# A change to a kernel

A Trainium2 kernel in Tile. Each change is traced through the code before it is run; then its result is given, and at the end why.

## The inputs

From the reference program:

~~~python
D_MODEL = 1024
BATCH = 1
SEQ = 512
DEPTH = 2
N_META = 16
CHUNK = 64
EPS = 1e-6
HG_HEADS = 4
HG_DIM = 128
HG_WIDTH = HG_HEADS * HG_DIM
RET_HEADS = 4
RET_DK = 32
RET_DV = 64
RET_QK_WIDTH = RET_HEADS * RET_DK
RET_V_WIDTH = RET_HEADS * RET_DV
ROPE_BASE = 10000.0
LRU_WIDTH = 256
LRU_BLOCKS = 4
LRU_BLOCK = LRU_WIDTH // LRU_BLOCKS
LRU_CONV = 4
LRU_C = 8.0
D_MIX = HG_WIDTH + RET_V_WIDTH + LRU_WIDTH
IN_SIZES = (HG_WIDTH, HG_WIDTH, HG_WIDTH, HG_WIDTH,
            RET_QK_WIDTH, RET_QK_WIDTH, RET_V_WIDTH, RET_V_WIDTH,
            LRU_WIDTH, LRU_WIDTH)
IN_COLS = sum(IN_SIZES)
IN_SPLITS = tuple(int(s) for s in np.cumsum(IN_SIZES)[:-1])
D_FF = 2816
FFN_CONV = 3
N_MIXERS = 2
N_ATTN_LAYERS = (DEPTH + 1) // 2
N_GMLP_LAYERS = DEPTH // 2
DIFF_HEADS = 8
DIFF_HEAD_DIM = D_MODEL // DIFF_HEADS // 2
DIFF_V_DIM = 2 * DIFF_HEAD_DIM
DIFF_QK_WIDTH = DIFF_HEADS * 2 * DIFF_HEAD_DIM
DIFF_V_WIDTH = DIFF_HEADS * DIFF_V_DIM
Q_BLOCK = 128
GMLP_GROUPS = 8
def setup_inputs(seed=0):
    out = dict(first_inputs(seed))
    for name, value in second_inputs(seed + 1).items():
        if name != "x":
            out[name + "_2"] = value
    return out
def setup_inputs(seed=0):
    import zlib
    import numpy as np
    out = dict(_drawn_inputs(seed))
    spreads = {}
    factors = {'lru_gate_a_b': 6.231, 'lru_gate_i_b': 4.59}
    for name, (base, spread) in spreads.items():
        noise = np.random.default_rng([zlib.crc32(name.encode()), seed]).standard_normal(out[name].shape)
        drawn = base * np.exp(spread * noise) if base else spread * noise
        out[name] = __import__('jax').numpy.asarray(drawn.astype(out[name].dtype))
    for name, factor in factors.items():
        out[name] = (out[name] * factor).astype(out[name].dtype)
    return out
~~~

## The kernel

This version passes the check below. Parts that the changes do not touch are left out, as marked.

~~~python
import math
from contextlib import ExitStack
import numpy as np
import concourse.bass as bass
import concourse.tile as tile
from concourse import mybir
F32 = mybir.dt.float32
F32R = mybir.dt.float32r
AF = mybir.ActivationFunctionType
ALU = mybir.AluOpType
AX = mybir.AxisListType
PSUM = bass.MemoryType.PSUM
P = 128
D = 1024
KD = D // P
T1 = 528
T2 = 512
NMETA = 16
FF = 2816
KF = FF // P
DEPTH = 2
EPS = 1e-6
LNEPS = 1e-5
FGROUPS = ((0, 6), (6, 14), (14, 22))
LEVELS = (32, 16, 8, 4, 2, 1)
TP = 576
LAM0 = 0.8 - 0.6 * math.exp(-0.3 * 0)
TABLES = {
# ... lines 29 to 32 left out
def _w1_order():
    order = []
    for h in range(4):
        order += [("f", h, 4 + h), ("q", h, h), ("v", h, 8 + h)]
    order += [("lx", 0, 22), ("lx", 1, 23), ("rq", 0, 16), ("rk", 0, 17), ("rv", 0, 18), ("rv", 1, 19)]
    order += [("hg", h, 12 + h) for h in range(4)]
    order += [("ly", 0, 24), ("ly", 1, 25), ("rg", 0, 20), ("rg", 1, 21)]
    return order
W1_ORDER = _w1_order()
_COLS = {}
# ... lines 43 to 57 left out
NCOLS = _layout_cols()
class WStream:
    RAW = 3
    SPLIT = 4
    HALF = 4 * P
    def __init__(self, nc, pool):
        self.nc, self.pool = nc, pool
        self.items, self.halves = [], []
        self.raw, self.sp = {}, {}
        self.n_dma = self.n_split = self.i = 0
    def add(self, key, ap):
        n = ap.shape[1]
        for a in range(0, n, self.HALF):
            self.halves.append((len(self.items), a, min(n, a + self.HALF)))
        self.items.append((key, ap, len(self.halves)))
    def _dma(self, upto):
        while self.n_dma < min(upto, len(self.items)):
            ap = self.items[self.n_dma][1]
            t = self.pool.tile([P, 2 * self.HALF], F32, tag="raw", name="wraw", bufs=self.RAW)
            self.nc.sync.dma_start(t[:, 0:ap.shape[1]], ap)
            self.raw[self.n_dma] = t
            self.n_dma += 1
    def prime(self):
        self._dma(self.RAW)
    def _split(self, upto):
        while self.n_split < min(upto, len(self.halves)):
            u, a, b = self.halves[self.n_split]
            self._dma(u + self.RAW)
            t, n = self.raw[u], b - a
            hi = self.pool.tile([P, self.HALF], F32R, tag="hi", name="whi", bufs=self.SPLIT)
            lo = self.pool.tile([P, self.HALF], F32R, tag="lo", name="wlo", bufs=self.SPLIT)
            self.nc.scalar.activation(out=hi[:, 0:n], in_=t[:, a:b], func=AF.Copy)
            self.nc.vector.tensor_tensor(lo[:, 0:n], t[:, a:b], hi[:, 0:n].bitcast(F32), ALU.subtract)
            self.sp[self.n_split] = (hi, lo, n // P)
            self.n_split += 1
    def get(self, key):
        u = self.halves[self.i][0]
        k, _, end = self.items[u]
        assert k == key, (k, key)
        while self.i < end:
            i = self.i
            self.i += 1
            self._split(i + self.SPLIT - 1)
            yield self.sp.pop(i)
class Model:
    def __init__(self, tc, io, stop=None):
        assert set(self.MERGE) == set(range(KD))
        self.tc, self.nc, self.io, self.stop = tc, tc.nc, io, stop
        self.pending_norm = None
        self.budget = 0.0
        self.table, self.table_load, self.table_users = None, None, []
    def col(self, name, j=0):
        c, n = _COLS[name]
        assert j < n
        return self.cols[:, c + j:c + j + 1]
    def tt(self, out, a, b, op):
        self.nc.vector.tensor_tensor(out, a, b, op)
    def ts(self, out, a, s1, op0, s2=None, op1=None):
        if op1 is None:
            self.nc.vector.tensor_scalar(out=out, in0=a, scalar1=s1, scalar2=None, op0=op0)
        else:
            self.nc.vector.tensor_scalar(out=out, in0=a, scalar1=s1, scalar2=s2, op0=op0, op1=op1)
    def stt(self, out, a, s, b, op0, op1):
        self.nc.vector.scalar_tensor_tensor(out=out, in0=a, scalar=s, in1=b, op0=op0, op1=op1)
    def after(self, later, earlier):
        self.tc.add_manual_dep(
            later.ins, earlier.ins.name,
            mybir.DependencyInfo(mybir.DependencyClass.NoSync, mybir.DependencyReason.DATA), reason="activation tables")
    def act(self, out, a, f, **k):
        want = TABLES.get(f)
        if want is not None and want != self.table:
            load = self.nc.scalar.preload_act_table_set(want)
            for i in self.table_users:
                self.after(load, i)
            self.table, self.table_load, self.table_users = want, load, []
        i = self.nc.scalar.activation(out=out, in_=a, func=f, **k)
        if want is not None:
            self.after(i, self.table_load)
            self.table_users.append(i)
    def mm(self, out, lhsT, rhs, start=True, stop=True, **k):
        self.nc.tensor.matmul(out, lhsT, rhs, start=start, stop=stop, **k)
    def split_scaled(self, src, gcol, hi, lo):
        self.act(hi, src, AF.Copy, scale=gcol)
        self.stt(lo, src, gcol, hi.bitcast(F32), ALU.mult, ALU.subtract)
    def split(self, src, hi, lo):
        self.act(hi, src, AF.Copy)
        self.tt(lo, src, hi.bitcast(F32), ALU.subtract)
    def unit(self, key, x):
        ps = self.new_g()
        parts = self.parts(ps)
        k, last = 0, self.ws.items[self.ws.halves[self.ws.i][0]][1].shape[1] // P - 1
        for hi, lo, n in self.ws.get(key):
            for j in range(n):
                wh, wl = hi[:, j * P:(j + 1) * P], lo[:, j * P:(j + 1) * P]
                xh, xl = x(k)
                for ww, xx, a, b in ((wh, xh, k == 0, False), (wh, xl, False, False), (wl, xh, False, k == last)):
                    for o, c in parts:
                        self.mm(o, ww, xx[:, c], start=a, stop=b)
                k += 1
            if self.budget and k <= last:
                self.advance(self.budget)
        if self.pending_norm is not None:
            f, self.pending_norm = self.pending_norm, None
            f()
        return ps
    def new_g(self):
        if self.T == T1:
            return self.psum.tile([P, 2, 512], F32, tag="g", name="g", bufs=2)
        return self.psum.tile([P, 512], F32, tag="g", name="g", bufs=4)
    def new_s(self):
        return self.psum.tile([P, 512], F32, tag="s", name="s", bufs=4)
    def hv(self, k):
        return self.h[k][:, T1 - self.T:T1]
    def parts(self, ps):
        if self.T == T1:
            return [(ps[:, 0, 0:264], slice(0, 264)), (ps[:, 1, 0:264], slice(264, 528))]
        return [(ps[:, :], slice(0, 512))]
    def pv(self, ps):
        if self.T == T1:
            return ps[:, :, 0:264]
        return ps[:, :]
    def tv(self, t, n0=0):
        v = t[:, n0:n0 + self.T]
        if self.T == T1:
            return v.rearrange("p (a b) -> p a b", a=2)
        return v
    def xg(self, k):
        return self.xhi[k], self.xlo[k]
    def prep(self, k, gname):
        T = self.T
        self.split_scaled(self.hv(k), self.col(gname, k), self.xhi[k][:, 0:T], self.xlo[k][:, 0:T])
        sq = self.np.tile([P, T1], F32, tag="sq", name="sq", bufs=1)
        if k == 0:
            self.act(self.ssq[:, 0:T], self.hv(k), AF.Square)
        else:
            self.act(sq[:, 0:T], self.hv(k), AF.Square)
            self.tt(self.ssq[:, 0:T], self.ssq[:, 0:T], sq[:, 0:T], ALU.add)
    def finish_norm(self):
        T = self.T
        if T == T1:
            pss = [self.new_s(), self.new_s()]
            parts = [(pss[0][:, 0:264], slice(0, 264)), (pss[1][:, 0:264], slice(264, 528))]
        else:
            pss = [self.new_s()]
            parts = [(pss[0][:, 0:512], slice(0, 512))]
        for o, c in parts:
            self.mm(o, self.ones_d, self.ssq[:, c])
        self.rsqrt_parts(self.rstd, parts, self.eps, EPS)
    def rsqrt_parts(self, out, parts, epscol, eps):
        n = max(c.stop for _, c in parts)
        w = self.np.tile([P, T1], F32, tag="nw", name="nw", bufs=1)
        x = self.np.tile([P, T1], F32, tag="nx", name="nx", bufs=1)
        for o, c in parts:
            self.act(out[:, c], o, AF.Ln, bias=epscol)
            self.ts(x[:, c], o, eps, ALU.add, -0.5, ALU.mult)
        self.act(out[:, 0:n], out[:, 0:n], AF.Exp, scale=-0.5)
        self.tt(w[:, 0:n], out[:, 0:n], out[:, 0:n], ALU.mult)
        self.tt(w[:, 0:n], w[:, 0:n], x[:, 0:n], ALU.mult)
        self.stt(out[:, 0:n], w[:, 0:n], 1.5, out[:, 0:n], ALU.add, ALU.mult)
    def units(self):
        io = self.io
        ws = self.ws
# ... lines 220 to 225 left out
        for l in range(DEPTH):
            self.ffn_units((1, l, 1), io["w2a_up"][l], io["w2a_down"][l])
            if l == 0:
                for h in range(8):
                    for n, kind in enumerate("qkv"):
                        ws.add((1, l, kind, h), io["wa_in"][n * 8 + h])
# ... lines 232 to 243 left out
    def ffn_seq(self):
        seq = []
        for gi, (a, b) in enumerate(FGROUPS):
            for n, f in enumerate(range(a, b)):
                seq.append(("up", f))
                if gi and n == 1:
                    seq.append(("down", gi - 1))
        seq.append(("down", len(FGROUPS) - 1))
        return seq
    def ffn_units(self, key, up, down):
        ws = self.ws
        for what, n in self.ffn_seq():
            if what == "up":
                ws.add(key + ("gate", n), up[n])
                ws.add(key + ("val", n), up[KF + n])
            else:
                a, b = FGROUPS[n]
                for m in range(KD):
                    ws.add(key + ("down", n, m), down[m][:, a * P:b * P])
    def run(self):
        tc, nc, io = self.tc, self.nc, self.io
        with ExitStack() as ctx:
            cp = ctx.enter_context(tc.tile_pool(name="const", bufs=1))
            hp = ctx.enter_context(tc.tile_pool(name="h", bufs=1))
            wp = ctx.enter_context(tc.tile_pool(name="w", bufs=1))
            self.np = ctx.enter_context(tc.tile_pool(name="norm", bufs=1))
            self.h = [hp.tile([P, T1], F32, name=f"h{k}") for k in range(KD)]
            self.xhi = [hp.tile([P, T1], F32R, name=f"xhi{k}") for k in range(KD)]
            self.xlo = [hp.tile([P, T1], F32R, name=f"xlo{k}") for k in range(KD)]
            self.ssq = hp.tile([P, T1], F32, name="ssq")
            self.rstd = hp.tile([P, T1], F32, name="rstd")
            self.cols = cp.tile([P, NCOLS], F32, name="cols")
            self.eps = cp.tile([P, 1], F32, name="eps")
            self.lneps = cp.tile([P, 1], F32, name="lneps")
            self.ones_d = cp.tile([P, P], F32, name="ones_d")
            self.ones_h = cp.tile([P, P], F32, name="ones_h")
            self.ones_b = cp.tile([P, P], F32, name="ones_b")
            self.ident = cp.tile([P, P], F32, name="ident")
            self.perm = cp.tile([P, P], F32, name="perm")
            self.tri = cp.tile([P, P], F32, name="tri")
            self.neg = cp.tile([P, P], F32, name="neg")
# ... lines 285 to 299 left out
            with tc.tile_pool(name="ps1", bufs=1, space=PSUM, reuse_waits="tile") as self.psum:
# ... lines 301 to 304 left out
            with tc.tile_pool(name="ps2", bufs=1, space=PSUM, reuse_waits="tile") as self.psum:
                self.block2()
    def dump(self):
        for k in range(KD):
            self.nc.sync.dma_start(self.io["dbg"][k][:, 0:self.T], self.hv(k))
    def phase(self, n):
        if self.stop == n:
            self.dump()
            return True
        return False
# ... lines 315 to 317 left out
        self.pending_norm = self.finish_norm
# ... lines 319 to 333 left out
    def ffn1(self, l):
        tc, nc = self.tc, self.nc
        nextg = f"norm_mix_g{l + 1}" if l + 1 < DEPTH else None
        with tc.tile_pool(name="ffn1", bufs=1, reuse_waits="tile") as fp:
            u = {}
            for kind in ("gate", "val"):
                for b in range(2):
                    u[kind, b] = fp.tile([P, 2 + T1], F32, name=f"u{kind}{b}")
                    nc.gpsimd.memset(u[kind, b][:, 0:2], 0.0)
            ghi, glo = {}, {}
            def conv(kind, f, ps):
                t = u[kind, f % 2]
                j = f + (KF if kind == "val" else 0)
                self.tt(self.tv(t, 2), self.pv(ps), self.tv(self.rstd), ALU.mult)
                y = fp.tile([P, T1], F32, tag="y" + kind, name="y", bufs=2)
                cw = f"ffn_conv_w{l}"
                self.act(y, t[:, 2:2 + T1], AF.Identity, scale=self.col(cw, 2 * 44 + j), bias=self.col(f"ffn_conv_b{l}", j))
                self.stt(y, t[:, 1:1 + T1], self.col(cw, 44 + j), y, ALU.mult, ALU.add)
                self.stt(y, t[:, 0:T1], self.col(cw, j), y, ALU.mult, ALU.add)
                return y
            for what, n in self.ffn_seq():
                if what == "up":
# ... lines 356 to 359 left out
                    ghi[n] = fp.tile([P, T1], F32R, tag="ghi", name="ghi", bufs=10)
                    glo[n] = fp.tile([P, T1], F32R, tag="glo", name="glo", bufs=10)
# ... lines 362 to 374 left out
    def prep_final(self, k):
        sq = self.np.tile([P, T1], F32, tag="sq", name="sq", bufs=1)
        if k == 0:
            self.act(self.ssq, self.h[k], AF.Square)
        else:
            self.act(sq, self.h[k], AF.Square)
            self.tt(self.ssq, self.ssq, sq, ALU.add)
    def block2(self):
        ps = self.new_s()
# ... lines 384 to 388 left out
        self.pending_norm = self.finish_norm
# ... lines 390 to 401 left out
    def ffn2(self, l, which, nextg):
        tc, nc = self.tc, self.nc
        key = (1, l, which)
        with tc.tile_pool(name="ffn2", bufs=1, reuse_waits="tile") as fp:
            ghi, glo = {}, {}
            for what, n in self.ffn_seq():
                if what == "up":
                    ps = self.unit(key + ("gate", n), self.xg)
                    yg = fp.tile([P, T2], F32, tag="yg", name="yg", bufs=3)
# ... lines 411 to 413 left out
                    yv = fp.tile([P, T2], F32, tag="yv", name="yv", bufs=3)
                    self.tt(yv, ps, self.rstd[:, 0:T2], ALU.mult)
                    self.tt(yv, yg, yv, ALU.mult)
                    ghi[n] = fp.tile([P, T2], F32R, tag="ghi", name="ghi", bufs=10)
                    glo[n] = fp.tile([P, T2], F32R, tag="glo", name="glo", bufs=10)
# ... lines 419 to 432 left out
    def start(self, gen, name):
        self.streams.append([gen, next(gen, None), name])
    def step(self, s):
        s[1] = next(s[0], None)
        if s[1] is None:
            self.streams.remove(s)
    def ready(self, s):
        return len(s[1]) < 3 or s[1][2]()
    def advance(self, budget):
        for s in list(self.streams):
            first = True
            while s[1] is not None and self.ready(s):
                kind, cost = s[1][:2]
                if (kind == "T" and not first) or (budget <= 0 and cost > 0):
                    break
                budget -= cost
                first = False
                self.step(s)
    def until(self, *flag):
        while flag not in self.flags:
            for s in list(self.streams):
                if self.ready(s):
                    self.step(s)
                    break
            else:
                raise AssertionError(flag)
    def finish_streams(self):
        while self.streams:
            self.advance(1000.0)
    def lb_setup(self):
        p = self.persist
        m, e0, e1, r = (p.tile([P, 4], F32, name=f"lbt{i}") for i in range(4))
        self.lbA, self.lbc1, self.lbc2 = (p.tile([P, 4], F32, name=f"lbc{i}") for i in range(3))
# ... lines 466 to 485 left out
        self.c8, self.nc8 = p.tile([P, 4], F32, name="c8"), p.tile([P, 4], F32, name="nc8")
        lam, e, s, s2, q = (p.tile([P, 4], F32, name=f"lrt{i}") for i in range(5))
# ... lines 488 to 491 left out
        self.act(e, e, AF.Exp, scale=-1.0)
# ... lines 493 to 505 left out
    MERGE = (0, 1, 2, 3, 6, 7, 4, 5)
    def mixer1(self, l):
        tc, nc, io = self.tc, self.nc, self.io
        self.streams = []
        self.flags = set()
        with ExitStack() as ctx:
            op = ctx.enter_context(tc.tile_pool(name="on", bufs=1, reuse_waits="tile"))
            self.on = [op.tile([P, T1], F32, name=f"on{k}") for k in range(KD)]
            mixp = tc.tile_pool(name="mix", bufs=1, reuse_waits="tile")
            self.mx = mx = mixp.__enter__()
            self.maskl = mx.tile([P, 7 * 64], F32, name="maskl")
            self.reset = mx.tile([P, TP], F32, name="reset")
            self.gw = mx.tile([P, 2, 2, P], F32, name="gw")
            nc.scalar.dma_start(self.reset, io["reset"])
            nc.scalar.dma_start(self.maskl, io["maskl"])
            self.sc = mx.tile([P, 4 * P], F32, name="sc")
            self.kz = mx.tile([P, 8 * P], F32, name="kz")
# ... lines 523 to 530 left out
            for kind, j, _ in W1_ORDER:
                ps = self.unit((0, l, kind, j), self.xg)
                if kind in "fqv":
# ... lines 534 to 537 left out
                    t = mx.tile([P, TP], F32, tag="h" + kind, name="h" + kind, bufs=2 if kind != "f" else 1)
# ... lines 539 to 544 left out
                elif kind == "lx":
                    t = mx.tile([P, 4 + T1], F32, tag="lx", name="lx", bufs=2)
# ... lines 547 to 551 left out
                elif kind in ("rq", "rk", "rv"):
                    t = mx.tile([P, T1], F32, tag=kind, name=kind, bufs=2 if kind == "rv" else 1)
# ... lines 554 to 557 left out
                else:
                    t = mx.tile([P, T1], F32, tag="gate", name="gate", bufs=2)
# ... lines 560 to 573 left out
            mp = ctx.enter_context(tc.tile_pool(name="merge", bufs=1, reuse_waits="tile"))
            mhi = [mp.tile([P, T1], F32R, name=f"mhi{k}") for k in range(KD)]
            mlo = [mp.tile([P, T1], F32R, name=f"mlo{k}") for k in range(KD)]
# ... lines 577 to 587 left out
    def two_parts(self):
        a, b = self.new_s(), self.new_s()
        return [(a[:, 0:264], slice(0, 264)), (b[:, 0:264], slice(264, 528))]
    def hgrn(self, l, hd, z, q, v):
        mx, nc = self.mx, self.nc
        def tmp(name, bufs):
            return mx.tile([P, TP], F32, tag=name, name=name, bufs=bufs)
# ... lines 595 to 598 left out
        self.act(t1, t1, AF.Exp, scale=-1.0)
        self.act(t1, t1, AF.Ln, bias=1.0)
# ... lines 601 to 616 left out
        eb, qe, kp, E = tmp("eb", 1), tmp("qe", 1), tmp("kp", 1), tmp("E", 2)
# ... lines 618 to 624 left out
        ps, ps2, ps3 = self.new_s(), self.new_s(), self.new_s()
# ... lines 626 to 631 left out
        vT = mx.tile([P, 640], F32, tag="vT", name="vT", bufs=1)
# ... lines 633 to 638 left out
        def level(m):
            E = tmp("E", 2)
            pt = mx.tile([P, TP], F32, tag=f"lev{m}", name="lev", bufs=1)
# ... lines 642 to 659 left out
        st = mx.tile([P, 8 * P], F32, tag="st", name="st", bufs=1)
# ... lines 661 to 668 left out
        sct = mx.tile([16, 16], F32, tag="sct", name="sct", bufs=1)
        for j in range(4):
# ... lines 671 to 677 left out
            mk = mx.tile([P, 7 * 64], F32, tag="mk", name="mk", bufs=1)
# ... lines 679 to 684 left out
        ps = self.new_s()
# ... lines 686 to 689 left out
        mk = mx.tile([P, 7 * 64], F32, tag="mk", name="mk", bufs=1)
# ... lines 691 to 705 left out
        sq, r = tmp("lev1", 1), tmp("lev2", 1)
# ... lines 707 to 712 left out
        for ps, c in parts:
# ... lines 714 to 717 left out
    def lru(self, l, x0, x1):
        mx, nc = self.mx, self.nc
        def tmp(m):
            return mx.tile([P, TP], F32, tag=f"lev{m}", name="lev", bufs=1)[:, 0:T1]
# ... lines 722 to 739 left out
        for c in range(2):
# ... lines 741 to 743 left out
            d = mx.tile([P, TP], F32, tag="E", name="E", bufs=2)[:, 0:T1]
# ... lines 745 to 758 left out
    def retention(self, l, rq, rk, v0, v1):
        mx, nc = self.mx, self.nc
        def tmp(name, bufs=1, n=T1):
            return mx.tile([P, n], F32, tag=name, name=name, bufs=bufs)
# ... lines 763 to 777 left out
        vt = []
# ... lines 779 to 788 left out
        for pair in range(2):
# ... lines 790 to 834 left out
            self.tt(o, o, r, ALU.mult)
            self.flags.add(("on", 4 + pair))
    def attention(self, l):
        tc, nc = self.tc, self.nc
        self.streams, self.flags = [], set()
        with tc.tile_pool(name="attn", bufs=1, reuse_waits="tile") as self.mx:
            mx = self.mx
            ohi = [mx.tile([P, T2], F32R, name=f"ohi{k}") for k in range(KD)]
            olo = [mx.tile([P, T2], F32R, name=f"olo{k}") for k in range(KD)]
            self.attn_setup()
            self.budget = 4.0
            raw = {}
            for h in range(8):
                for kind in "qkv":
                    ps = self.unit((1, l, kind, h), self.xg)
                    if kind == "q" and h >= 3:
                        self.until("a", h - 3)
                    t = mx.tile([P, T2], F32, tag="a" + kind, name="a" + kind, bufs=3)
                    self.tt(t, ps, self.rstd[:, 0:T2], ALU.mult)
                    raw[kind] = t
                    if kind == "v":
                        self.start(self.diff_head(raw["q"], raw["k"], raw["v"], ohi[h], olo[h], h), f"a{h}")
                    self.advance(4.0)
            self.finish_streams()
            self.budget = 0.0
            for m in range(KD):
                ps = self.unit((1, l, "aout", m), lambda k: (ohi[k], olo[k]))
                self.tt(self.hv(m), ps, self.hv(m), ALU.add)
                self.prep(m, f"ffn2_norm{l}")
            self.pending_norm = self.finish_norm
    def attn_setup(self):
        mx = self.mx
        self.lam = mx.tile([P, 1], F32, name="lam")
        self.gq = mx.tile([P, 1], F32, name="gq")
        self.gs = mx.tile([P, 1], F32, name="gs")
        pr = mx.tile([P, 2], F32, name="lampr")
        ones = mx.tile([P, P], F32, name="ones")
        self.nc.vector.memset(ones, 1.0)
        self.ts(self.gq, self.col("q_norm"), 64 ** -0.5, ALU.mult)
        self.ts(self.gs, self.col("subln"), 1.0 - LAM0, ALU.mult)
        self.tt(pr[:, 0:1], self.col("lamq1"), self.col("lamk1"), ALU.mult)
        self.tt(pr[:, 1:2], self.col("lamq2"), self.col("lamk2"), ALU.mult)
        ps = self.new_s()
        self.mm(ps[:, 0:2], ones, pr)
        self.act(pr, ps[:, 0:2], AF.Exp)
        self.tt(self.lam, pr[:, 1:2], pr[:, 0:1], ALU.subtract)
        self.ts(self.lam, self.lam, -LAM0, ALU.add)
    def diff_head(self, q, k, v, ohi, olo, h):
        mx, nc = self.mx, self.nc
        def tmp(name, bufs=2, n=T2):
            return mx.tile([P, n], F32, tag=name, name=name, bufs=bufs)
        yield "V", 0.1, lambda: h < 2 or ("qk", h - 1) in self.flags
        sq, sk = tmp("sq"), tmp("sk")
        self.act(sq, q, AF.Square)
        self.act(sk, k, AF.Square)
        yield "T", 5.2
        p1, p2, p3 = self.new_s(), self.new_s(), self.new_s()
        self.mm(p1, self.ones_b, sq)
        self.mm(p2, self.ones_b, sk)
        for j in range(4):
            nc.tensor.transpose(p3[:, j * P:(j + 1) * P], v[:, j * P:(j + 1) * P], self.ident)
        vT = tmp("vT", 3)
        self.act(vT, p3, AF.Copy)
        self.rsqrt_parts(sq, [(p1[:, :], slice(0, 512))], self.eps, EPS)
        self.stt(q, q, self.gq, sq, ALU.mult, ALU.mult)
        self.rsqrt_parts(sk, [(p2[:, :], slice(0, 512))], self.eps, EPS)
        self.stt(k, k, self.col("k_norm"), sk, ALU.mult, ALU.mult)
        self.flags.add(("qk", h))
        o = tmp("ao", 3)
        aTs = {}
        def scores(i):
            L = (i + 1) * P
            ps = (self.new_s(), self.new_s())
            for c in range(2):
                r = slice(64 * c, 64 * c + 64)
                self.mm(ps[c][:, 0:L], q[r, i * P:L], k[r, 0:L])
            return ps
        def softmax(i, ps):
            L = (i + 1) * P
            m, zz = tmp("am", 4, 2), tmp("az", 4, 2)
            p = (tmp("p0", 2), tmp("p1", 2))
            for c in range(2):
                self.tt(ps[c][:, i * P:L], ps[c][:, i * P:L], self.neg, ALU.add)
                nc.vector.tensor_reduce(out=m[:, c:c + 1], in_=ps[c][:, 0:L], op=ALU.max, axis=AX.X)
            self.ts(m, m, -1.0, ALU.mult)
            for c in range(2):
                self.act(p[c][:, 0:L], ps[c][:, 0:L], AF.Exp, bias=m[:, c:c + 1], accum_out=zz[:, c:c + 1])
            nc.vector.reciprocal(zz, zz)
            self.tt(zz[:, 1:2], zz[:, 1:2], self.lam, ALU.mult)
            self.ts(p[1][:, 0:L], p[1][:, 0:L], zz[:, 1:2], ALU.mult)
            self.stt(p[0][:, 0:L], p[0][:, 0:L], zz[:, 0:1], p[1][:, 0:L], ALU.mult, ALU.add)
            return p[0]
        def trans(i, a):
            ps = self.new_s()
            for j in range(i + 1):
                nc.tensor.transpose(ps[:, j * P:(j + 1) * P], a[:, j * P:(j + 1) * P], self.ident)
            aT = tmp("aT")
            self.act(aT[:, 0:(i + 1) * P], ps[:, 0:(i + 1) * P], AF.Copy)
            return aT
        def ov(i, aT):
            ps = self.new_s()
            for j in range(i + 1):
                self.mm(ps[:, 0:P], vT[:, j * P:(j + 1) * P], aT[:, j * P:(j + 1) * P], j == 0, j == i)
            self.act(o[:, i * P:(i + 1) * P], ps[:, 0:P], AF.Copy)
        a, aT = {}, {}
        for i in range(6):
            yield "T", 2.5 if i < 4 else 0.1
            if 2 <= i:
                ov(i - 2, aT[i - 2])
            if 1 <= i < 5:
                aT[i - 1] = trans(i - 1, a[i - 1])
            if i < 4:
                ps = scores(i)
            if i < 4:
                a[i] = softmax(i, ps)
        so = tmp("so")
        self.act(so, o, AF.Square)
        yield "T", 3.2
        p1 = self.new_s()
        self.mm(p1, self.ones_h, so)
        self.rsqrt_parts(so, [(p1[:, :], slice(0, 512))], self.eps, EPS)
        self.stt(o, o, self.gs, so, ALU.mult, ALU.mult)
        self.split(o, ohi, olo)
        self.flags.add(("a", h))
    def gmlp(self, l):
        tc, nc, io = self.tc, self.nc, self.io
        self.streams, self.flags = [], set()
        with tc.tile_pool(name="gmlp", bufs=1, reuse_waits="tile") as self.mx:
            mx = self.mx
            bv = mx.tile([P, 2 * D], F32, name="bv")
            wT = mx.tile([P, 8, P], F32, name="wT")
            wsum = mx.tile([P, 8, P], F32, name="wsum")
            bs = mx.tile([P, 8, P], F32, name="bs")
            ones = mx.tile([P, P], F32, name="gones")
# ... lines 969 to 972 left out
            vt = [mx.tile([P, 2 * D], F32, name=f"vt{n}") for n in range(4)]
            st = [mx.tile([P, 4, 6], F32, name=f"st{n}") for n in range(4)]
            self.rtok = mx.tile([P, 4], F32, name="rtok")
            self.tt(wT, wT, self.tri.rearrange("p (g t) -> p g t", g=1).to_broadcast([P, 8, P]), ALU.mult)
            for half in range(2):
                ps = self.new_s()
                self.mm(ps, ones, wT[:, 4 * half:4 * half + 4, :].rearrange("p g t -> p (g t)"))
                self.act(wsum[:, 4 * half:4 * half + 4, :].rearrange("p g t -> p (g t)"), ps, AF.Copy)
            for n in range(4):
                pss = [(self.new_g if n % 2 == 0 else self.new_s)() for _ in range(4)]
                for kp in range(4):
                    for kk, (wh, wl, _) in enumerate(self.ws.get((1, l, "gv", n, kp))):
                        k = 2 * kp + kk
                        for t in range(4):
                            c = slice(t * P, (t + 1) * P)
                            self.mm(pss[t], self.xhi[k][:, c], wh, k == 0, False)
                            self.mm(pss[t], self.xlo[k][:, c], wh, False, False)
                            self.mm(pss[t], self.xhi[k][:, c], wl, False, k == 7)
                    if n == 0 and kp == 1:
                        self.pending_norm()
                        self.pending_norm = None
                        self.token_rstd()
                c = slice(n * 512, (n + 1) * 512)
                for t in range(4):
                    self.stt(vt[t][:, c], pss[t], self.rtok[:, t:t + 1], bv[:, c], ALU.mult, ALU.add)
# ... lines 998 to 1000 left out
            def spatial():
                for t in range(4):
                    yield "V", 0.8
                    mv, r, nm = (mx.tile([P, n], F32, tag="ln" + str(i), name="ln", bufs=2) for i, n in enumerate((2, 1, 1)))
                    nc.vector.bn_aggr(out=mv, in_=st[t])
                    w, x = (mx.tile([P, 1], F32, tag="lw" + str(i), name="lw", bufs=2) for i in range(2))
                    self.act(r, mv[:, 1:2], AF.Ln, bias=self.lneps)
                    self.act(r, r, AF.Exp, scale=-0.5)
                    self.ts(x, mv[:, 1:2], LNEPS, ALU.add, -0.5, ALU.mult)
                    self.tt(w, r, r, ALU.mult)
                    self.tt(w, w, x, ALU.mult)
                    self.stt(r, w, 1.5, r, ALU.add, ALU.mult)
                    self.stt(nm, mv[:, 0:1], -1.0, r, ALU.mult, ALU.mult)
                    self.act(vt[t], vt[t], AF.Identity, scale=r, bias=nm)
                for j in range(16):
# ... lines 1016 to 1020 left out
                    tb = mx.tile([P, P], F32, tag="tb", name="tb", bufs=2)
                    s = mx.tile([P, T2], F32, tag="sg", name="sg", bufs=2)
# ... lines 1023 to 1026 left out
                    ghi[j] = mx.tile([P, T2], F32R, tag="ghi", name="ghi", bufs=9)
                    glo[j] = mx.tile([P, T2], F32R, tag="glo", name="glo", bufs=9)
                    self.split(s, ghi[j], glo[j])
            self.start(spatial(), "s")
            def out(half):
                while 8 * half + 7 not in ghi:
                    self.advance(100.0)
                for m in range(KD):
                    ps = self.unit((1, l, "gout", half, m), lambda k: (ghi[8 * half + k], glo[8 * half + k]))
                    if half == 0:
                        self.stt(self.hv(m), ps, self.col("gmlp_b_out", m), self.hv(m), ALU.add, ALU.add)
                    else:
                        self.tt(self.hv(m), ps, self.hv(m), ALU.add)
                        self.prep(m, f"ffn2_norm{l}")
            for half in range(2):
                for j in range(8 * half, 8 * half + 8):
                    ps = self.unit((1, l, "gu", j), self.xg)
                    u = mx.tile([P, T2], F32, tag="u", name="u", bufs=8)
# ... lines 1045 to 1050 left out
    def gcol(self, which, j):
        return self.col("ln_g" if which == "g" else "ln_b", j)
    def token_rstd(self):
        mx = self.mx
        ps = self.new_s()
        for t in range(4):
            self.mm(ps[:, t:t + 1], self.ssq[:, t * P:(t + 1) * P], self.ones_d[:, 0:1])
        w, x = (mx.tile([P, 4], F32, name=f"tr{i}") for i in range(2))
        r = self.rtok
        self.act(r, ps[:, 0:4], AF.Ln, bias=self.eps)
        self.act(r, r, AF.Exp, scale=-0.5)
        self.ts(x, ps[:, 0:4], EPS, ALU.add, -0.5, ALU.mult)
        self.tt(w, r, r, ALU.mult)
        self.tt(w, w, x, ALU.mult)
        self.stt(r, w, 1.5, r, ALU.add, ALU.mult)
def _tiles(w, order=None):
    K, N = w.shape
    a = w.reshape(K // P, P, N // P, P).transpose(2, 1, 0, 3).reshape(N // P, P, K)
    return a if order is None else a[order]
def _cols_of(v):
    return np.asarray(v).reshape(-1, P).T
def _twice(v):
    v = np.asarray(v).reshape(-1)
    return np.concatenate([v, v]).reshape(P, 1)
def _padded(v):
    v = np.asarray(v).reshape(-1)
    return np.concatenate([v, np.zeros(P - v.size, v.dtype)]).reshape(P, 1)
def host_arrays(i):
# ... lines 1079 to 1091 left out
    a["wa_in"] = _tiles(i["attn_w_in_2"][0])
# ... lines 1093 to 1095 left out
    a["wg_v"] = g[:, 2 * D:].reshape(4, 2, P, 4, 512).transpose(3, 0, 2, 1, 4).reshape(4, 4, P, 1024)
# ... lines 1097 to 1131 left out
    ident = np.eye(P, dtype=f)
# ... lines 1133 to 1136 left out
    ones_b = (p[:, None] // 64 == p[None, :] // 64).astype(f) / f(64)
# ... lines 1138 to 1160 left out
def body(tc, io, stop=None, **flags):
    m = Model(tc, io, stop)
    for n, v in flags.items():
        setattr(m, n, v)
    with tc.tile_pool(name="persist", bufs=1) as m.persist:
        m.run()
def kernel(**inputs):
    import concourse.bacc as _bacc
    import concourse.tile as _tile
    from concourse.bass_utils import run_bass_kernel_spmd as _run
    nc = _bacc.Bacc("TRN2", target_bir_lowering=False, num_devices=1)
    arrays = host_arrays({n: np.asarray(v) for n, v in inputs.items()})
    io = {n: nc.dram_tensor(n, a.shape, F32, kind="ExternalInput").ap() for n, a in arrays.items()}
    io["out"] = nc.dram_tensor("out", (KD, P, T2), F32, kind="ExternalOutput").ap()
    with _tile.TileContext(nc) as tc:
        body(tc, io)
    r = _run(nc, [arrays], core_ids=[0])
    return np.ascontiguousarray(r.results[0]["out"].reshape(D, T2).T)[None]
~~~

## The check

Each version is built for the chip and then run in the instruction-level simulator with its race detector on. The run must end, and the outputs must be finite and agree with the reference within bounds. A version can fail by a data race, a semaphore race, a deadlock, NaN or inf, wrong values, a read of memory that it has not written, or a refusal by the build. The simulator fills memory that was never written with NaN and refuses most reads of bytes that still belong to an earlier tile. Tile gives a tile its slot at its first write; tiles of one tag take their slots in the order in which the code first writes them, while other ready work may be reordered; a deadlock over slots is found when the kernel is built.

## Change 1, to the kernel above

~~~diff
--- before.py
+++ after.py
@@ -226,9 +226,10 @@
         for l in range(DEPTH):
             self.ffn_units((1, l, 1), io["w2a_up"][l], io["w2a_down"][l])
             if l == 0:
-                for h in range(8):
+                for g in range(2):
                     for n, kind in enumerate("qkv"):
-                        ws.add((1, l, kind, h), io["wa_in"][n * 8 + h])
+                        for kp in range(4):
+                            ws.add((1, l, kind, g, kp), io["wa_in"][2 * n + g, kp])
                 for m in range(KD):
                     ws.add((1, l, "aout", m), io["wa_out"][m])
             else:
@@ -834,6 +835,32 @@
             self.rsqrt_parts(r, parts, self.eps, EPS)
             self.tt(o, o, r, ALU.mult)
             self.flags.add(("on", 4 + pair))
+    def tok_chunk(self, keys, new):
+        pss = [new() for _ in range(4)]
+        k = 0
+        for n, key in enumerate(keys):
+            for wh, wl, _ in self.ws.get(key):
+                for t in range(4):
+                    c = slice(t * P, (t + 1) * P)
+                    self.mm(pss[t], self.xhi[k][:, c], wh, k == 0, False)
+                    self.mm(pss[t], self.xlo[k][:, c], wh, False, False)
+                    self.mm(pss[t], self.xhi[k][:, c], wl, False, k == KD - 1)
+                k += 1
+            if n == 1 and self.pending_norm is not None:
+                f, self.pending_norm = self.pending_norm, None
+                f()
+            if self.budget:
+                self.advance(self.budget)
+        return pss
+    def small_rsqrt(self, out, ms, eps, epscol, scale=1.0):
+        n = out.shape[1]
+        x, w = (self.np.tile([P, 8], F32, tag=f"sr{i}", name="sr", bufs=4)[:, 0:n] for i in range(2))
+        self.act(out, ms, AF.Ln, bias=epscol, scale=scale)
+        self.ts(x, ms, -0.5 * scale, ALU.mult, -0.5 * eps, ALU.add)
+        self.act(out, out, AF.Exp, scale=-0.5)
+        self.tt(w, out, out, ALU.mult)
+        self.tt(w, w, x, ALU.mult)
+        self.stt(out, w, 1.5, out, ALU.add, ALU.mult)
     def attention(self, l):
         tc, nc = self.tc, self.nc
         self.streams, self.flags = [], set()
@@ -841,20 +868,38 @@
             mx = self.mx
             ohi = [mx.tile([P, T2], F32R, name=f"ohi{k}") for k in range(KD)]
             olo = [mx.tile([P, T2], F32R, name=f"olo{k}") for k in range(KD)]
+            self.rtok = mx.tile([P, 4], F32, name="rtok")
             self.attn_setup()
             self.budget = 4.0
-            raw = {}
-            for h in range(8):
+            self.pending_norm = self.token_rstd
+            for g in range(2):
+                qk, rq, vt = {}, [], []
                 for kind in "qkv":
-                    ps = self.unit((1, l, kind, h), self.xg)
-                    if kind == "q" and h >= 3:
-                        self.until("a", h - 3)
-                    t = mx.tile([P, T2], F32, tag="a" + kind, name="a" + kind, bufs=3)
-                    self.tt(t, ps, self.rstd[:, 0:T2], ALU.mult)
-                    raw[kind] = t
+                    pss = self.tok_chunk([(1, l, kind, g, kp) for kp in range(4)], self.new_g)
+                    for t in range(4):
+                        r = self.rtok[:, t:t + 1]
+                        x = mx.tile([P, 512], F32, tag="a" + kind, name="a" + kind, bufs=8 if kind == "v" else 4)
+                        self.act(x, pss[t], AF.Copy, scale=r)
+                        if kind == "v":
+                            vt.append(x)
+                            continue
+                        sq = mx.tile([P, 512], F32, tag="sq", name="sq", bufs=2)
+                        ss, rr = (mx.tile([P, 8], F32, tag=f"ss{kind}{i}", name="ss", bufs=8) for i in range(2))
+                        self.act(sq, x, AF.Square)
+                        nc.vector.tensor_reduce(out=ss, in_=sq.rearrange("p (g d) -> p g d", d=64), op=ALU.add, axis=AX.X)
+                        self.small_rsqrt(rr, ss, EPS, self.eps, 1.0 / 64)
+                        if kind == "k":
+                            v = x.rearrange("p (g d) -> p g d", d=64)
+                            self.tt(v, v, rr.rearrange("p (g d) -> p g d", d=1).to_broadcast([P, 8, 64]), ALU.mult)
+                        else:
+                            rq.append(rr)
+                        qk.setdefault(kind, []).append(x)
+                    if kind == "k":
+                        for j in range(4):
+                            h = 4 * g + j
+                            self.start(self.diff_head(h, j, qk["q"], qk["k"], rq, vt, ohi[h], olo[h]), f"a{h}")
                     if kind == "v":
-                        self.start(self.diff_head(raw["q"], raw["k"], raw["v"], ohi[h], olo[h], h), f"a{h}")
-                    self.advance(4.0)
+                        self.flags.add(("v", g))
             self.finish_streams()
             self.budget = 0.0
             for m in range(KD):
@@ -879,46 +924,38 @@
         self.act(pr, ps[:, 0:2], AF.Exp)
         self.tt(self.lam, pr[:, 1:2], pr[:, 0:1], ALU.subtract)
         self.ts(self.lam, self.lam, -LAM0, ALU.add)
-    def diff_head(self, q, k, v, ohi, olo, h):
+    def diff_head(self, h, j, qs, ks, rq, vt, ohi, olo):
         mx, nc = self.mx, self.nc
+        hc = slice(j * P, (j + 1) * P)
         def tmp(name, bufs=2, n=T2):
             return mx.tile([P, n], F32, tag=name, name=name, bufs=bufs)
-        yield "V", 0.1, lambda: h < 2 or ("qk", h - 1) in self.flags
-        sq, sk = tmp("sq"), tmp("sk")
-        self.act(sq, q, AF.Square)
-        self.act(sk, k, AF.Square)
-        yield "T", 5.2
-        p1, p2, p3 = self.new_s(), self.new_s(), self.new_s()
-        self.mm(p1, self.ones_b, sq)
-        self.mm(p2, self.ones_b, sk)
-        for j in range(4):
-            nc.tensor.transpose(p3[:, j * P:(j + 1) * P], v[:, j * P:(j + 1) * P], self.ident)
-        vT = tmp("vT", 3)
-        self.act(vT, p3, AF.Copy)
-        self.rsqrt_parts(sq, [(p1[:, :], slice(0, 512))], self.eps, EPS)
-        self.stt(q, q, self.gq, sq, ALU.mult, ALU.mult)
-        self.rsqrt_parts(sk, [(p2[:, :], slice(0, 512))], self.eps, EPS)
-        self.stt(k, k, self.col("k_norm"), sk, ALU.mult, ALU.mult)
-        self.flags.add(("qk", h))
+        yield "T", 0.0, lambda: h < 3 or ("a", h - 3) in self.flags
+        qT, kT = tmp("qT", 3), tmp("kT", 3)
+        for src, dst, g in ((qs, qT, self.gq), (ks, kT, self.col("k_norm"))):
+            ps = self.new_s()
+            for t in range(4):
+                nc.tensor.transpose(ps[:, t * P:(t + 1) * P], src[t][:, hc], self.ident)
+            self.act(dst, ps, AF.Copy, scale=g)
         o = tmp("ao", 3)
-        aTs = {}
+        so = tmp("so", 3, 4)
         def scores(i):
             L = (i + 1) * P
             ps = (self.new_s(), self.new_s())
             for c in range(2):
                 r = slice(64 * c, 64 * c + 64)
-                self.mm(ps[c][:, 0:L], q[r, i * P:L], k[r, 0:L])
+                self.mm(ps[c][:, 0:L], qT[r, i * P:L], kT[r, 0:L])
             return ps
         def softmax(i, ps):
             L = (i + 1) * P
-            m, zz = tmp("am", 4, 2), tmp("az", 4, 2)
-            p = (tmp("p0", 2), tmp("p1", 2))
+            m, zz = tmp("am", 6, 2), tmp("az", 6, 2)
+            r = rq[i][:, 2 * j:2 * j + 2]
+            p = (tmp("p0", 4), tmp("p1", 2))
             for c in range(2):
                 self.tt(ps[c][:, i * P:L], ps[c][:, i * P:L], self.neg, ALU.add)
                 nc.vector.tensor_reduce(out=m[:, c:c + 1], in_=ps[c][:, 0:L], op=ALU.max, axis=AX.X)
-            self.ts(m, m, -1.0, ALU.mult)
+            self.stt(m, m, -1.0, r, ALU.mult, ALU.mult)
             for c in range(2):
-                self.act(p[c][:, 0:L], ps[c][:, 0:L], AF.Exp, bias=m[:, c:c + 1], accum_out=zz[:, c:c + 1])
+                self.act(p[c][:, 0:L], ps[c][:, 0:L], AF.Exp, scale=r[:, c:c + 1], bias=m[:, c:c + 1], accum_out=zz[:, c:c + 1])
             nc.vector.reciprocal(zz, zz)
             self.tt(zz[:, 1:2], zz[:, 1:2], self.lam, ALU.mult)
             self.ts(p[1][:, 0:L], p[1][:, 0:L], zz[:, 1:2], ALU.mult)
@@ -926,35 +963,39 @@
             return p[0]
         def trans(i, a):
             ps = self.new_s()
-            for j in range(i + 1):
-                nc.tensor.transpose(ps[:, j * P:(j + 1) * P], a[:, j * P:(j + 1) * P], self.ident)
-            aT = tmp("aT")
+            for b in range(i + 1):
+                nc.tensor.transpose(ps[:, b * P:(b + 1) * P], a[:, b * P:(b + 1) * P], self.ident)
+            aT = tmp("aT", 4)
             self.act(aT[:, 0:(i + 1) * P], ps[:, 0:(i + 1) * P], AF.Copy)
             return aT
         def ov(i, aT):
             ps = self.new_s()
-            for j in range(i + 1):
-                self.mm(ps[:, 0:P], vT[:, j * P:(j + 1) * P], aT[:, j * P:(j + 1) * P], j == 0, j == i)
-            self.act(o[:, i * P:(i + 1) * P], ps[:, 0:P], AF.Copy)
+            for b in range(i + 1):
+                self.mm(ps[:, 0:P], aT[:, b * P:(b + 1) * P], vt[b][:, hc], b == 0, b == i)
+            oc = slice(i * P, (i + 1) * P)
+            self.act(o[:, oc], ps[:, 0:P], AF.Copy)
+            sq = tmp("osq", 2, P)
+            self.act(sq, ps[:, 0:P], AF.Square, accum_out=so[:, i:i + 1])
         a, aT = {}, {}
         for i in range(6):
-            yield "T", 2.5 if i < 4 else 0.1
+            yield "T", 2.0 if i < 4 else 0.1, lambda: i < 2 or ("v", h // 4) in self.flags
             if 2 <= i:
                 ov(i - 2, aT[i - 2])
             if 1 <= i < 5:
                 aT[i - 1] = trans(i - 1, a[i - 1])
             if i < 4:
-                ps = scores(i)
-            if i < 4:
-                a[i] = softmax(i, ps)
-        so = tmp("so")
-        self.act(so, o, AF.Square)
-        yield "T", 3.2
-        p1 = self.new_s()
-        self.mm(p1, self.ones_h, so)
-        self.rsqrt_parts(so, [(p1[:, :], slice(0, 512))], self.eps, EPS)
-        self.stt(o, o, self.gs, so, ALU.mult, ALU.mult)
-        self.split(o, ohi, olo)
+                a[i] = softmax(i, scores(i))
+        yield "T", 1.5
+        ro = tmp("ro", 2, 4)
+        self.small_rsqrt(ro, so, EPS, self.eps, 1.0 / P)
+        ov_ = o.rearrange("p (i e) -> p i e", e=P)
+        self.tt(ov_, ov_, ro.rearrange("p (i e) -> p i e", e=1).to_broadcast([P, 4, P]), ALU.mult)
+        yield "T", 0.7
+        ps = self.new_s()
+        for i in range(4):
+            nc.tensor.transpose(ps[:, i * P:(i + 1) * P], o[:, i * P:(i + 1) * P], self.ident)
+        self.act(ohi, ps, AF.Copy, scale=self.gs)
+        self.stt(olo, ps, self.gs, ohi.bitcast(F32), ALU.mult, ALU.subtract)
         self.flags.add(("a", h))
     def gmlp(self, l):
         tc, nc, io = self.tc, self.nc, self.io
@@ -978,20 +1019,13 @@
                 ps = self.new_s()
                 self.mm(ps, ones, wT[:, 4 * half:4 * half + 4, :].rearrange("p g t -> p (g t)"))
                 self.act(wsum[:, 4 * half:4 * half + 4, :].rearrange("p g t -> p (g t)"), ps, AF.Copy)
+            norm = self.pending_norm
+            def both():
+                norm()
+                self.token_rstd()
+            self.pending_norm = both
             for n in range(4):
-                pss = [(self.new_g if n % 2 == 0 else self.new_s)() for _ in range(4)]
-                for kp in range(4):
-                    for kk, (wh, wl, _) in enumerate(self.ws.get((1, l, "gv", n, kp))):
-                        k = 2 * kp + kk
-                        for t in range(4):
-                            c = slice(t * P, (t + 1) * P)
-                            self.mm(pss[t], self.xhi[k][:, c], wh, k == 0, False)
-                            self.mm(pss[t], self.xlo[k][:, c], wh, False, False)
-                            self.mm(pss[t], self.xhi[k][:, c], wl, False, k == 7)
-                    if n == 0 and kp == 1:
-                        self.pending_norm()
-                        self.pending_norm = None
-                        self.token_rstd()
+                pss = self.tok_chunk([(1, l, "gv", n, kp) for kp in range(4)], self.new_g if n % 2 == 0 else self.new_s)
                 c = slice(n * 512, (n + 1) * 512)
                 for t in range(4):
                     self.stt(vt[t][:, c], pss[t], self.rtok[:, t:t + 1], bv[:, c], ALU.mult, ALU.add)
@@ -1003,13 +1037,7 @@
                     yield "V", 0.8
                     mv, r, nm = (mx.tile([P, n], F32, tag="ln" + str(i), name="ln", bufs=2) for i, n in enumerate((2, 1, 1)))
                     nc.vector.bn_aggr(out=mv, in_=st[t])
-                    w, x = (mx.tile([P, 1], F32, tag="lw" + str(i), name="lw", bufs=2) for i in range(2))
-                    self.act(r, mv[:, 1:2], AF.Ln, bias=self.lneps)
-                    self.act(r, r, AF.Exp, scale=-0.5)
-                    self.ts(x, mv[:, 1:2], LNEPS, ALU.add, -0.5, ALU.mult)
-                    self.tt(w, r, r, ALU.mult)
-                    self.tt(w, w, x, ALU.mult)
-                    self.stt(r, w, 1.5, r, ALU.add, ALU.mult)
+                    self.small_rsqrt(r, mv[:, 1:2], LNEPS, self.lneps)
                     self.stt(nm, mv[:, 0:1], -1.0, r, ALU.mult, ALU.mult)
                     self.act(vt[t], vt[t], AF.Identity, scale=r, bias=nm)
                 for j in range(16):
@@ -1055,18 +1083,14 @@
         ps = self.new_s()
         for t in range(4):
             self.mm(ps[:, t:t + 1], self.ssq[:, t * P:(t + 1) * P], self.ones_d[:, 0:1])
-        w, x = (mx.tile([P, 4], F32, name=f"tr{i}") for i in range(2))
-        r = self.rtok
-        self.act(r, ps[:, 0:4], AF.Ln, bias=self.eps)
-        self.act(r, r, AF.Exp, scale=-0.5)
-        self.ts(x, ps[:, 0:4], EPS, ALU.add, -0.5, ALU.mult)
-        self.tt(w, r, r, ALU.mult)
-        self.tt(w, w, x, ALU.mult)
-        self.stt(r, w, 1.5, r, ALU.add, ALU.mult)
+        self.small_rsqrt(self.rtok, ps[:, 0:4], EPS, self.eps)
 def _tiles(w, order=None):
     K, N = w.shape
     a = w.reshape(K // P, P, N // P, P).transpose(2, 1, 0, 3).reshape(N // P, P, K)
     return a if order is None else a[order]
+def _wide(w):
+    n = w.shape[1] // 512
+    return w.reshape(4, 2, P, n, 512).transpose(3, 0, 2, 1, 4).reshape(n, 4, P, 1024)
 def _cols_of(v):
     return np.asarray(v).reshape(-1, P).T
 def _twice(v):
@@ -1089,11 +1113,11 @@
     a["w2a_down"] = np.stack([_tiles(i["ffn1_w_down_2"][l]) for l in range(2)])
     a["w2b_up"] = np.stack([_tiles(i["ffn2_w_gate_up_2"][l]) for l in range(2)])
     a["w2b_down"] = np.stack([_tiles(i["ffn2_w_down_2"][l]) for l in range(2)])
-    a["wa_in"] = _tiles(i["attn_w_in_2"][0])
+    a["wa_in"] = _wide(i["attn_w_in_2"][0])
     a["wa_out"] = _tiles(i["attn_w_out_2"][0])
     g = np.asarray(i["gmlp_w_in_2"][0])
     a["wg_u"] = _tiles(g[:, :2 * D])
-    a["wg_v"] = g[:, 2 * D:].reshape(4, 2, P, 4, 512).transpose(3, 0, 2, 1, 4).reshape(4, 4, P, 1024)
+    a["wg_v"] = _wide(g[:, 2 * D:])
     a["wg_out"] = _tiles(i["gmlp_w_out_2"][0]).reshape(KD, P, 2, D).transpose(0, 2, 1, 3)
     c = {}
     for l in range(2):
~~~

### Trace

**Step 1. Inventory, in diff order.**
- `units`: attention input weights become 2 groups × q/k/v × 4 items of [P,1024].
- `tok_chunk`: four PSUM tiles, 8 k-blocks, pending norm after key 1, one `advance` per key.
- `small_rsqrt`: tags `sr0`, `sr1` in the norm pool, bufs 4.
- `attention`: `rtok`; `aq`/`ak` bufs 4, `av` bufs 8; `sq`; `ssq0/1`, `ssk0/1` bufs 8; head streams start after k; flag `("v", g)`. The `until("a", h - 3)` and the per-kind `advance` are removed.
- `diff_head`: `qT`, `kT`, `ao`, `so` bufs 3; `p0` 4, `aT` 4, `osq` 2, `ro` 2; output is token-major, then transposed.
- `gmlp`, `token_rstd`: reuse the helpers.
- Host: `_wide` for `wa_in` and `wg_v`.

**Step 2. Weight layout.** With 1024×3072 weights, `n` is 6 and `_wide` gives (6,4,P,1024). `io["wa_in"][2 * n + g, kp]` reaches index 5 at most. Each item is two halves of 512 columns, so `k` runs 0..7 over four keys. `start` is true at k=0 and the group closes at `k == KD - 1`. Each tile is a full bank of 512 fp32. The order in `units` matches the order of `get`, so the assert holds.

**Step 3. Norm.** Does replacing `finish_norm` lose `rstd`? Attention now scales with `rtok`. `token_rstd` writes it in the first q chunk after key 1, before the first `scale=r`. `ssq` was finished by `prep` beforehand. In `gmlp`, `both` calls `norm` and then `token_rstd`, as the removed code did.

**Step 4. Arithmetic.** `small_rsqrt` forms x = -0.5(scale·ms + eps) and then r(1.5 + x·r²), one Newton step. `rr` holds 8 group values, and head j takes columns 2j and 2j+1 in `r = rq[i][:, 2 * j:2 * j + 2]`. The mask is added before that scale, so its size after scaling depends on the hidden value of `neg`. The max is multiplied by -r with r positive, consistent with `scale=r[:, c:c + 1]`. `ov` uses `aT` as lhsT and token-major V, giving [query, e]. `so[:, i:i + 1]` is written for i=0..3 before `ro`. The final transposes return feature-major output, where `gs` is per partition. Operands are legal: `stt` has one PSUM tensor, and no GpSimd instruction reads PSUM.

**Step 5. Space.** Bytes per partition, with small tiles taken at 32. The attention pool: ohi/olo 32768, aq/ak/av 32768, sq 4096, qT/kT 12288, ao 6144, p0/p1/aT 20480, osq 1024, ones 512, small tiles 1728, in all 111808. Outside it: h/xhi/xlo 50688, ssq/rstd 4224, weights 28672, norm 6592, constants 3648, in all 93824. The total is 205632 of about 212992. The column table and persistent tiles are partly hidden, so the remainder cannot be closed fully, though about 7,200 bytes are left for them.

**Step 6. Stream schedule.** `advance(4.0)` takes at most one T step per stream. Group 0's q and k chunks have no streams. Heads 0..3 start after k. In the v chunk:
- Advance 1: heads 0, 1 and 2 do their input transposes (cost 0). Head 3 needs `("a", 0)`.
- Advance 2: heads 0 and 1 do i=0; the budget is spent.
- Advance 3: heads 0 and 1 do i=1.
- Advance 4: heads 0 and 1 wait for V; head 2 does i=0.

Flag `("v", 0)` is then set. In group 1's q chunk:
- Advance 5: heads 0, 1 at i=2. Advance 6: the same at i=3.
- Advance 7: heads 0, 1 at i=4; head 2 at i=1.
- Advance 8: heads 0, 1 at i=5; head 2 at i=2.

Head 0 has not set `("a", 0)`, so head 3 has transposed nothing.

**Step 7. The `aq` slots.** Next in the code, group 1's q eviction writes four new `aq` tiles. All four slots hold group 0's q. Head 3 will read each of them in `nc.tensor.transpose(..., src[t][:, hc], self.ident)`. So the first new `aq` tile cannot get a slot until head 3's transposes run. In the k chunk, advance 9 takes head 0 through `ro`. Advance 10 takes it through its last step, and only then does head 3 emit its transposes.

**Step 8. Can reordering rescue it?** Group 1's k chunk needs the four `g` banks, which the blocked q evictions have not read. Its matmuls for keys 0 and 1 stand before head 3's transposes in the code. In program order that already closes a cycle on TensorE. Could the scheduler lift head 3's transposes over those matmuls? Their `qT` slot is free once head 0's scores are done, and group 0's `aq`/`ak` are ready. Their PSUM tile is of tag `s`, first written in code order. The `s` tile just before head 3 among head 0's work is head 0's final `ps`, written by transposes of the normalised `o`. That `o` needs `ro` from `small_rsqrt`.

**Step 9. The `sr` tags.** `small_rsqrt` takes `sr0` and `sr1`. In code order group 1's q eviction calls it four times before head 0's call in advance 9. Their first writes must therefore precede head 0's. Each of them reads `ss`, computed from the new `x` in `aq`, which is blocked. The chain is:
- new `aq` waits for head 3's transposes;
- those wait, by `s` order, for head 0's last transposes;
- those wait for `ro`, by `sr` order, for group 1's q `small_rsqrt`;
- that waits for the new `aq`.

Reordering of ready work does not break this, since every link is data, tag order or the wait for a slot of the full `aq` tag. Four `sr` buffers do not matter, as order rather than count binds.

**Step 10. Other tags.** `p0`: at most one live tile in each of three active heads, against 4. `aT`: likewise three, against 4. `av` 8 and `ssq1` 8 cover both groups. `qT`, `kT`, `ao`, `so` are held to three heads by `("a", h - 3)`. `ak` has 4 slots as well, but head 3 is emitted in advance 10, before group 1's k eviction, so its own reads are ahead in the code.

**Step 11. Forecast.** The math, layout and norm order hold on the printed lines. The removed `until` had kept heads in step with reuse of the q tiles; now `aq` with 4 buffers is rewritten while head 3 has not read it. The cycle of steps 7 to 9 is expected on every schedule, and the slot allocation at build should meet it before any value is computed. The unseen size of the column table is the weaker risk. A deadlock is forecast.

Verdict before the run: it deadlocks (chance of passing: 6 in 100).

### Result

The version deadlocked.

~~~text
DeadlockException: Deadlock detected!
Tile aq_19538 (needed by I-19539, InstActivation from kernel.py::133) is waiting for a slot of tag 'aq' (without tag= or offset=, a tile's tag is its name) of pool 'attn' (bufs=4); all of that tag's slots are held by aq_18619, aq_18634, aq_18649, aq_18664.
Tile whi_19689 (needed by I-19691, InstActivation from kernel.py::89) is waiting for a slot of tag 'hi' of pool 'w' (bufs=4); all of that tag's slots are held by whi_19461, whi_19477, whi_19604, whi_19620.
Tile wraw_19765 (needed by I-19766, InstDMACopy from kernel.py::77) is waiting for a slot of tag 'raw' of pool 'w' (bufs=3); all of that tag's slots are held by wraw_19459, wraw_19602, wraw_19687.
Tile g_19598 (needed by I-19608, InstMatmult from kernel.py::138) is waiting for a slot of tag 'g' (without tag= or offset=, a tile's tag is its name) of pool 'ps2' (bufs=4); all of that tag's slots are held by g_19182, g_19183, g_19184, g_19185.
If the tiles on a line above must be live at the same time, raise bufs= for their tag or give some of them another tag.
  line 1199, in kernel: with _tile.TileContext(nc) as tc:
~~~

## Trying a fix

Steps 6 to 9 found this fault. `aq_19538` is group 1's first q tile; the four holders of tag `aq` (bufs=4) are group 0's, still unread by head 3. `g_19598` is queued behind the blocked evictions. A repair can emit head 3's transposes before those evictions.

~~~diff
--- before.py
+++ after.py
@@ -877,4 +877,6 @@
                 for kind in "qkv":
                     pss = self.tok_chunk([(1, l, kind, g, kp) for kp in range(4)], self.new_g)
+                    if g and kind == "q":
+                        self.until("t", 4 * g - 1)
                     for t in range(4):
                         r = self.rtok[:, t:t + 1]
@@ -937,4 +939,5 @@
                 nc.tensor.transpose(ps[:, t * P:(t + 1) * P], src[t][:, hc], self.ident)
             self.act(dst, ps, AF.Copy, scale=g)
+        self.flags.add(("t", h))
         o = tmp("ao", 3)
         so = tmp("so", 3, 4)
~~~

`until` finishes heads 0 to 2, then emits head 3's q and k transposes, all before group 1 rewrites `aq` and `ak`. `("v", 0)` is already set, so every stream it needs is ready. The 8 buffers of `av` and `ssq1` cover both groups. No bytes are added, whereas 8 buffers for `aq` would need 8192 against about 7,200 left. The risk is a hidden second fault: the space total or the hidden value of `neg`. Chance of passing: 88 in 100.

The patched version passed the check.

The passing run confirms that emitting head 3's transposes before group 1's q eviction ends the deadlock; the patched version was not run on a chip. The patch cures the fault for the check and keeps the change. `until` steps the first ready stream, so heads 1 and 2 are also emitted to their ends, though the gate needs head 0 alone; that gives up their interleaving with later chunks. A wider start gate with more `qT` and `kT` buffers is another place to try.

## Why change 1 failed

The rule that decides the case is given with the check: Tile assigns a slot at a tile's first write, and tiles of one tag are first written in code order. A rewrite of a full tag therefore needs the old readers of at least one of the tiles that hold its slots to be free of anything that waits for the rewrite.

Before the change, `self.until("a", h - 3)` stood before the q tile's first write. It drove the head whose tiles were to be replaced to its end, which matched `bufs=3`. The change removed that line and let four heads share each q tile, while the gate of `diff_head` still held back the fourth.

On a chip. The build stops while the instructions are being ordered, so no program exists and nothing reaches a chip.

The trace in hindsight. Steps 6 and 7 decided it. The message confirms the full `aq` tag and the `g` wait of step 8. Recounted, index 5, the sum 111808 + 93824 = 205632 bytes and the advance numbers 1 to 10 all stand, and about 7,200 bytes are left. The `s` and `sr` chain of steps 8 and 9 follows from the code, but the message does not print it, so it remains likely as the reason that reordering could not help. Step 4 left the value of `neg` to omitted lines, and step 5 the column table. The patched version changes neither the arithmetic nor the space, and its pass settles both for the check.

To carry over. When a change makes several delayed streams share one set of tiles, check that the last stream's reads are emitted before the code rewrites that tag, or that neither they nor anything they depend on waits for the rewrite. Count the scheduler calls up to the rewrite, and follow each gate that can hold back the last reader.
